# A change to a kernel

A Trainium2 kernel in Tile. Each change is traced through the code before it is run; then its result is given, and at the end why.

## The inputs

From the reference program:

~~~python
D_MODEL = 1024
BATCH = 1
SEQ = 1024
DEPTH = 1
POOL_WINDOWS = (2, 4, 8, 16)
N_POOL_GROUPS = len(POOL_WINDOWS)
POOL_WIDTH = D_MODEL
POOL_GROUP = POOL_WIDTH // N_POOL_GROUPS
HEAD_DIM = 64
N_Q_HEADS = D_MODEL // HEAD_DIM
N_KV_HEADS = 2
GQA_GROUP = N_Q_HEADS // N_KV_HEADS
WINDOW = 128
BLOCK = 128
ROPE_DIM = HEAD_DIM // 4
ROPE_THETA = 500000.0
Q_WIDTH = N_Q_HEADS * HEAD_DIM
KV_WIDTH = N_KV_HEADS * HEAD_DIM
D_FF = 2816
CONV_WIDTH = 3
EPS = 1e-6
IN_WIDTH = POOL_WIDTH + Q_WIDTH + 2 * KV_WIDTH + 2 * D_MODEL
DEPTH_2 = 2
CTX_LEN = 256
GRID_W = 64
Q_BLOCK = 128
ROPE_THETA_2 = 10000.0
NORM_EPS = 1e-6
N_MIXERS = 2
GQA_HEADS = 16
GQA_KV_HEADS = 4
GQA_GROUP_2 = GQA_HEADS // GQA_KV_HEADS
GQA_HEAD_DIM = 64
GQA_WIDTH = GQA_HEADS * GQA_HEAD_DIM
GQA_KV_WIDTH = GQA_KV_HEADS * GQA_HEAD_DIM
GQA_IN_COLS = 2 * GQA_KV_WIDTH + 2 * GQA_WIDTH
GQA_CTX_COLS = 2 * GQA_KV_WIDTH
MLA_HEADS = 16
MLA_NOPE = 64
MLA_ROPE = 32
MLA_V = 64
MLA_Q_LORA = 384
def setup_inputs(seed=0):
    out = dict(first_inputs(seed))
    for name, value in second_inputs(seed + 1).items():
        if name != "x":
            out[name + "_2"] = value
    return out
def setup_inputs(seed=0):
    import zlib
    import numpy as np
    out = dict(_drawn_inputs(seed))
    spreads = {}
    factors = {'b_gate': 2.956,
     'q_norm': 8.0,
     'k_norm': 8.0,
     'sinks': 8.0,
     'conv_b': 4.179,
     'ctx_2': 8.0,
     'c_ctx_2': 4.734,
     'l0_b_mod_2': 8.0,
     'l0_norm_2': 8.0,
     'l0_q_norm_2': 8.0,
     'l0_k_norm_2': 8.0,
     'l1_b_mod_2': 8.0,
     'l1_norm_2': 8.0,
     'l1_kv_a_norm_2': 8.0,
     'l1_q_a_norm_2': 8.0,
     'l1_w_q_b_2': 5.495,
     'l1_q_norm_2': 8.0,
     'l1_k_nope_norm_2': 8.0,
     'l1_k_rope_norm_2': 8.0}
    for name, (base, spread) in spreads.items():
        noise = np.random.default_rng([zlib.crc32(name.encode()), seed]).standard_normal(out[name].shape)
        drawn = base * np.exp(spread * noise) if base else spread * noise
        out[name] = __import__('jax').numpy.asarray(drawn.astype(out[name].dtype))
    for name, factor in factors.items():
        out[name] = (out[name] * factor).astype(out[name].dtype)
    return out
~~~

## The kernel

This version passes the check below. Parts that the changes do not touch are left out, as marked.

~~~python
from contextlib import ExitStack, nullcontext
import concourse.bass as bass
import concourse.tile as tile
from concourse import mybir
from concourse.masks import make_identity
F32 = mybir.dt.float32
F32R = mybir.dt.float32r
BF16 = mybir.dt.bfloat16
I32 = mybir.dt.int32
AF = mybir.ActivationFunctionType
ALU = mybir.AluOpType
AX = mybir.AxisListType
PSUM = bass.MemoryType.PSUM
DRAM = bass.MemoryType.DRAM
P = 128
D = 1024
S = 1024
L = 256
KD = D // P
EPS = 1e-6
NEG = -1.0e30
FF = 2816
# ... lines 23 to 30 stand in the diff
    ("n1", 8), ("b1q", 64), ("b1k", 64), ("sink", 16), ("bgate", 16), ("pscale", 8),
    ("n2", 8), ("cw", 132), ("cb", 44), ("l0n", 8), ("l0b", 24), ("l1n", 8), ("l1b", 24),
]
SMALL2 = [
    ("l0q", 64), ("l0qp", 64), ("l0k", 64), ("l0kp", 64),
]
SMALL3 = [
    ("kva", 256), ("qa", 384), ("l1q", 96), ("l1qp", 32), ("kr", 32), ("krp", 32), ("kn", 64),
]
class Unit:
    def __init__(self):
        self.pts = {}
class Kernel:
    def __init__(self, ctx, tc, I, out, dbg=None):
        self.ctx, self.tc, self.nc, self.I, self.out = ctx, tc, tc.nc, I, out
# ... lines 46 to 52 left out
    def pri(self, key):
        n = CFG[2]["pri"].get(key)
        return self.tc.high_priority(n) if n else nullcontext()
    def t(self, pool, tag, shape, dt, bufs):
        self.n += 1
        return pool.tile(list(shape), dt, tag=tag, name=f"{tag}_{self.n}", bufs=bufs)
    def w2(self, tag, bufs, n=512, dt=F32):
        return self.t(self.B, tag, (P, n), dt, bufs)
    def sm(self, n, dt=F32):
        return self.t(self.SM, f"sm{n}", (P, n), dt, 24 if n <= 8 else 8)
    def ps(self, tag, dt=F32, shape=(P, 512)):
        return self.t(self.G, tag, shape, dt, self.gbufs[tag])
    def dram(self, name, shape, dt=F32):
        return self.DR.tile(list(shape), dt, tag=name, name=name, bufs=1)
    def load(self, dst, src):
        with self.tc.issue_after(self.pin.ins) if self.pin else nullcontext():
            return self.nc.sync.dma_start(dst, src)
    def store(self, dst, src, key):
        queue = self.nc.gpsimd if key in CFG[2]["sq"] else self.nc.sync
# ... lines 72 to 75 left out
    def split(self, hi, lo, src):
        self.nc.scalar.copy(hi, src)
        self.nc.vector.tensor_tensor(lo, src, hi.bitcast(F32), op=ALU.subtract)
    def high(self, e, hi, src):
        if e == "A":
            self.nc.scalar.copy(hi, src)
        else:
            self.engine(e).tensor_scalar(hi, src, 1.0, 1.0, ALU.mult, ALU.mult)
    def engine(self, e):
        return self.nc.gpsimd if e == "P" else self.nc.vector
    def load_w(self, src, n, tag="w"):
        with self.pri("w"):
            return self.load_w_(src, n, tag)
    def load_w_(self, src, n, tag="w"):
# ... lines 90 to 93 left out
        hi = self.t(pool, tag + "h", (P, size), F32R, nh)
        lo = self.t(pool, tag + "l", (P, size), F32R, nh)
# ... lines 96 to 98 left out
        eng = nc.gpsimd if self.wlo and self.nw % self.wlo == 0 else nc.vector
        eng.tensor_tensor(lo[:, :n], raw[:, :n], hi[:, :n].bitcast(F32), op=ALU.subtract)
        return hi, lo
    def load_wk(self, src, K, width, tag="w"):
        per = self.wb[tag][0] // width
        out = []
        for k0 in range(0, K, per):
            kk = min(per, K - k0)
            hi, lo = self.load_w(src[:, k0 * width:(k0 + kk) * width], kk * width, tag)
# ... lines 108 to 116 left out
    def proj_fm(self, w, x, evac, order, K=KD, tag="GF", wtag="w"):
# ... lines 118 to 180 left out
    def norm_apply_(self, rb, xs, n, outs, scale, shift=None, step=512, spare=()):
        nc = self.nc
        tag, bufs = self.nh
        for c in range(0, n, step):
            cs = slice(c, min(n, c + step))
            for k in range(KD):
                hi, lo = (a[:, cs] for a in outs(k))
                h = self.w2(tag, bufs)[:, :cs.stop - c]
                nc.vector.scalar_tensor_tensor(h, xs(k)[:, cs], scale(k), rb[:, cs], ALU.mult, ALU.mult)
                if shift is None:
                    nc.scalar.copy(hi, h)
                    eng = nc.gpsimd if k in spare else nc.vector
# ... lines 193 to 203 left out
        for nm, w in parts:
            self.so[nm] = tile_[:, o:o + w]
            o += w
    def setup(self):
        nc, tc, ctx = self.nc, self.tc, self.ctx
# ... lines 209 to 216 left out
        self.identr = c([P, P], F32R, "identr")
# ... lines 218 to 227 left out
    def transpose_blocks(self, src, dst, tag, evac="act"):
        nc = self.nc
        for g0 in range(0, len(src), 4):
            g = min(4, len(src) - g0)
            pt = self.ps(tag, F32R)
            for i in range(g):
                nc.tensor.transpose(pt[:, i * P:(i + 1) * P], src[g0 + i], self.identr)
            s = pt[:, :g * P].bitcast(F32)
            d = dst[g0 // 4]
            if len(d.shape) == 3:
                s = s.rearrange("p (g j) -> p g j", g=g)
            if evac == "act":
                nc.scalar.copy(d, s)
            else:
                nc.vector.tensor_copy(d, s)
    def rope_tables_b1(self):
        nc, I = self.nc, self.I
# ... lines 245 to 259 left out
        parts = (6.28125, 0.00193500518798828125, 3.019915981956753e-07)
        half_pi, lim = 1.5707963705062866, 3.1415925
        for i, quarter in enumerate((0.0, 0.25)):
# ... lines 263 to 278 left out
    def head_norm(self, ps, nh, d, post, tag="q"):
# ... lines 280 to 289 left out
    def partial_rope_b1(self, qn, gain, t0, nh):
        nc = self.nc
        qg = self.w2("qa", 2)[:, :2 * nh * 64]
# ... lines 293 to 301 left out
        for a0, a1 in ((0, 8), (8, 0)):
# ... lines 303 to 309 left out
    def block1(self):
        nc, tc, I = self.nc, self.tc, self.I
# ... lines 312 to 320 left out
        self.T = op("T1", "right")
# ... lines 322 to 327 left out
        K = [[self.t(self.KV, f"K{kv}{p}", (P, S), F32R, 1) for p in range(2)] for kv in range(2)]
        V = [self.t(self.KV, f"V{kv}", (P, 8, 64), F32, 1) for kv in range(2)]
# ... lines 330 to 338 left out
        def make_h(rb, xs):
            H = [(self.t(self.H, "h", (P, 512), F32R, 16), self.t(self.H, "h", (P, 512), F32R, 16))
# ... lines 341 to 345 left out
        X = [x_first(k) for k in range(KD)]
        H = make_h(self.norm_stats(lambda k: X[k], 512, "GX"), lambda k: X[k])
        self.rope_tables_b1()
        for c in range(2):
# ... lines 350 to 367 left out
            for i, (ch, u) in enumerate(units):
                q1 = stage.pop(i)()
# ... lines 370 to 372 left out
                for j in range(2):
                    t = 2 * u + j
                    back = self.window_front(ch, 4 * c + t, q1[:, 4 * j:4 * j + 4], K[ch // 2], V[ch // 2])
# ... lines 376 to 387 left out
            if c == 0:
                X = {}
# ... lines 390 to 393 left out
                H = make_h(rb, xs)
# ... lines 395 to 399 left out
    def advance(self, gens, n):
        while gens and n:
            try:
                next(gens[0])
                n -= 1
            except StopIteration:
                gens.pop(0)
    def out_b1(self):
# ... lines 408 to 410 left out
        Y = {}
# ... lines 412 to 436 left out
        nc, I = self.nc, self.I
# ... lines 438 to 464 left out
        nc, tc, I = self.nc, self.tc, self.I
# ... lines 466 to 468 left out
        T = op("T2", "right")
# ... lines 470 to 475 left out
        tiles = {}
# ... lines 477 to 532 left out
    def keys_b1(self, c, xtm, K, V):
        nc = self.nc
        w = self.load_wk(self.I["w_kv"], KD, 256, "v")
        for t0 in (4 * c, 4 * c + 2):
# ... lines 537 to 539 left out
            kc = self.w2("qb", 2)[:, :256]
            nc.scalar.copy(kc.rearrange("p (t c) -> p t c", t=2), pv[:, :, 0:128])
            kn = self.head_norm(kc, 4, 64, 1.0)
            kg = self.partial_rope_b1(kn, self.so["b1k"], t0, 2)
# ... lines 544 to 553 left out
    def queries_b1(self, xtm, w, t0):
# ... lines 555 to 557 left out
        qg = self.partial_rope_b1(qn, self.so["b1q"], t0, 4)
        hl = self.t(self.T, "qs", (P, 8, 2, 64), F32R, 2)
        self.split(hl[:, :, 0, :], hl[:, :, 1, :], qg.rearrange("p (h j) -> p h j", h=8))
        def rest():
            q1 = self.t(self.T, "q1", (P, 8, P), F32R, 2)
# ... lines 563 to 567 left out
    def pool_branch(self, c, g, xfm, carry, before):
        nc, I = self.nc, self.I
        win = WINDOWS[g]
        ph, us, sums, tps = [], [], [], []
# ... lines 572 to 583 left out
        def window_sums(j):
            cur = us[j]
            sh = 1
            while sh < win:
                nx = self.t(self.T, "u", (P, 528), F32, 4)
                lo = 2 * sh - 1
# ... lines 590 to 633 left out
    def attn_gate(self, c, g, xfm, bt):
        nc = self.nc
        tas = []
        def evac(m, _, ps):
            ta = self.w2("tp", 4)
            nc.scalar.activation(ta, ps, AF.Tanh, bias=self.bg2[:, 8 + m:9 + m], scale=0.5)
            tas.append(ta)
# ... lines 641 to 650 left out
    def window_front(self, ch, n, q1, K, V):
        with self.pri("wf"):
            return self.window_front_(ch, n, q1, K, V)
    def window_front_(self, ch, n, q1, K, V):
# ... lines 655 to 658 left out
        for hp in range(2):
            ps = self.ps("GS")
            for j in range(2):
                for part in range(2):
                    self.score = nc.tensor.matmul(ps[:, j * 256:(j + 1) * 256], lhsT=q1[:, 2 * hp + j],
                                                  rhs=K[part][:, k0 * P:k0 * P + 256], start=part == 0,
                                                  stop=part == 1)
            nc.vector.tensor_tensor(p[:, 2 * hp:2 * hp + 2, :], ps.rearrange("p (h j) -> p h j", h=2),
                                    mk.unsqueeze(1).to_broadcast([P, 2, 256]), op=ALU.add)
        nm = self.sm(4)
        nc.vector.tensor_reduce(nm, p, axis=AX.X, op=ALU.max, negate=True)
        nm2 = self.sm(4)
        nc.vector.tensor_tensor(nm2, nm, self.nsink[:, 4 * ch:4 * ch + 4], op=ALU.min)
        es = self.sm(4)
        nc.vector.tensor_tensor(es, nm2, self.so["sink"][:, 4 * ch:4 * ch + 4], op=ALU.add)
        es2 = self.sm(4)
        nc.scalar.activation(es2, es, AF.Exp)
        sums = self.sm(4)
        for h in range(4):
            nc.scalar.activation(p[:, h], p[:, h], AF.Exp, bias=nm2[:, h:h + 1], accum_out=sums[:, h:h + 1])
        tot = self.sm(4)
        nc.vector.tensor_tensor(tot, sums, es2, op=ALU.add)
        rs = self.sm(4)
# ... lines 682 to 686 left out
        def back(bt, blk):
            po = self.ps("GO")
            order = (0, 2, 1, 3)
            for kt in kts:
                tp = self.ps("GX")
                for j, h in enumerate(order):
                    nc.tensor.transpose(tp[:, j * P:(j + 1) * P], p[:, h, kt * P:(kt + 1) * P], self.ident)
                pt = self.t(self.T, "pt", (P, 512), F32, 3)
                nc.scalar.copy(pt, tp)
                for a in range(2):
                    nc.tensor.matmul(po[64 * a:64 * a + 64, 0:256], lhsT=V[:, k0 + kt],
# ... lines 698 to 747 stand in the diff
        sums = self.t(self.T, "sums", (P, 2, 16), F32, 2)
        self.nc.gpsimd.memset(sums, 0.0)
        return sums
    def attn_select(self):
        nc = self.nc
        e = self.t(self.T, "rt", (16, 2, P), F32, 1)[:, 0, 0:8]
        nc.vector.tensor_tensor(e, self.ident[0:16, 0:8], self.ident[0:16, 8:16], op=ALU.add)
        self.sel = self.t(self.T, "sel", (16, 4, 2, 64), F32R, 1)
        for a in range(2):
            nc.vector.tensor_copy(self.sel[:, :, a], e.rearrange("c (m a) -> c m a", a=2)[:, :, a:a + 1]
                                  .to_broadcast([16, 4, 64]))
    def attn_finish(self, sums, order, o, y):
        nc = self.nc
        tot = self.sm(16)
        nc.vector.tensor_tensor(tot, sums[:, 0], sums[:, 1], op=ALU.add)
        rs = self.sm(16)
        nc.vector.reciprocal(rs, tot)
        hl = self.t(self.T, "rhl", (P, 2, 2, 4, 2), F32R, 1)
        src = rs.rearrange(order, a=2, i=2)
        nc.vector.tensor_scalar(hl[:, :, 0], src, 0.5, None, ALU.mult)
        nc.vector.scalar_tensor_tensor(hl[:, :, 1], src, 0.5, hl[:, :, 0].bitcast(F32), ALU.mult, ALU.subtract)
        yield
        pt = self.ps("GX", F32R)
        for i in range(2):
            nc.tensor.transpose(pt[0:16, i * P:(i + 1) * P], hl[:, i].rearrange("p b m a -> p (b m a)"), self.identr)
        rt = self.t(self.T, "rt", (16, 2, P), F32R, 1)
        nc.scalar.copy(rt, pt[0:16, 0:256].bitcast(F32).rearrange("p (i j) -> p i j", i=2))
        yield
        for i in range(2):
            pb = self.ps("GX")
# ... lines 778 to 780 left out
            cs = slice(512 * i, 512 * i + 512)
# ... lines 782 to 784 left out
    def probs(self, u, k0, kk, js):
        with self.pri("p"):
            return self.probs_(u, k0, kk, js)
    def probs_(self, u, k0, kk, js):
        nc = self.nc
        tp = self.ps("GX")
        for i in range(kk):
            for a, j in enumerate(js):
                o = (i * len(js) + a) * P
                nc.tensor.transpose(tp[:, o:o + P], u.p[j][:, (k0 + i) * P:(k0 + i + 1) * P], self.ident)
        pt = self.t(self.T, "pt", (P, 512), F32, self.ptbufs)
        if self.how[(k0 // 4) * 2 + js[0]] == "A":
            nc.scalar.copy(pt, tp)
        else:
            nc.vector.tensor_copy(pt, tp)
        for i in range(kk):
            for a, j in enumerate(js):
                o = (i * len(js) + a) * P
                u.pts[(k0 + i, j)] = pt[:, o:o + P]
    def values(self, u):
        with self.pri("v"):
            return self.values_(u)
# ... lines 807 to 828 stand in the diff
                self.probs(bu, 0, 4, (int(o[1]),))
            elif o[0] == "b" and bu:
# ... lines 831 to 847 stand in the diff
        o = self.w2(tag, 2)
        ov = o[:, :2 * nh * d].rearrange("p (t h d) -> p t h d", t=2, h=nh)
        t2 = self.w2("qc", 1)
        tv = t2[:, :2 * nh * d].rearrange("p (t h d) -> p t h d", t=2, h=nh)
        bc = lambda a: a[:, t0:t0 + 2].unsqueeze(2).to_broadcast([P, 2, nh, a.shape[-1]])
        nc.vector.tensor_tensor(ov, qn, bc(c), op=ALU.mult)
        q = d // 4
        for a in range(4):
            b = a ^ 1
            nc.gpsimd.tensor_tensor(tv[:, :, :, a * q:(a + 1) * q], qn[:, :, :, b * q:(b + 1) * q],
# ... lines 858 to 860 left out
    def rope_gain(self, pool, cos, sin, g, gp, d, name):
# ... lines 862 to 864 left out
        bc = lambda a: a.unsqueeze(1).to_broadcast([P, 8, d])
# ... lines 866 to 868 left out
    def h_tiles(self, pool, tag, n, bufs):
        out = []
        for _ in range(KD):
            hl = self.t(pool, tag, (P, 2, n), F32R, bufs)
            out.append((hl[:, 0], hl[:, 1]))
# ... lines 874 to 877 left out
    def l0_proj(self, H0, hc, make_h1, pools):
        nc, I = self.nc, self.I
        right, left = pools
        self.K = [[self.t(right, f"k{g}{p}", (P, S), F32R, 1) for p in range(2)] for g in range(4)]
        self.Kc = [self.t(right, f"kc{g}", (P, 2, L), F32R, 1) for g in range(4)]
        self.V = self.t(right, "v", (P, 10, 4, 64), F32, 1)
        qc, qs = self.l0_tabs["q"]
        kc, ks = self.l0_tabs["k"]
        lag = []
        def keys(x, w, t0, ctx):
# ... lines 888 to 891 left out
            if ctx:
                kg = self.w2("qa", 2).rearrange("p (t h d) -> p t h d", t=2, h=4)
                nc.gpsimd.tensor_tensor(kg.rearrange("p t h d -> p (t h) d"), kv.rearrange("p t h d -> p (t h) d"),
                                        self.so["l0k"].unsqueeze(1).to_broadcast([P, 8, 64]), op=ALU.mult)
            else:
                kg = self.axial_rope(kv, kc, ks, t0, 4, 64, "qa")
            src = kg.rearrange("p t h d -> p (t h) d")
            hls = []
            hi = self.t(self.T, "qs", (P, 8, 2, 64), F32R, self.qsbufs)
            lo = self.t(self.T, "qs", (P, 8, 2, 64), F32R, self.qsbufs)
            srcb = src.unsqueeze(2).to_broadcast([P, 8, 2, 64])
            self.split(hi, lo, srcb)
            def rest():
                for g in range(4):
                    for part, hl in enumerate((hi, lo)):
                        dst = self.Kc[g][:, part] if ctx else self.K[g][part][:, t0 * P:(t0 + 2) * P]
                        self.transpose_blocks([hl[:, t * 4 + g].rearrange("p a j -> p (a j)") for t in range(2)],
                                              [dst], "GX")
            lag.append(rest)
        def values(x, w, t0, ctx):
            ps = self.ps("GQ")
            self.pair_tm(ps, x, w, t0, 256)
            kt = 8 if ctx else t0
            pv = ps.rearrange("p (t h d) -> p t h d", t=2, h=4)
            nc.scalar.copy(self.V[:, kt:kt + 2], pv)
        def queries(g):
            def f(x, w, t0, ctx):
                ps = self.ps("GQ")
                self.pair_tm(ps, x, w, t0, 256)
                qn = self.head_norm(ps, 8, 64, 0.125)
                qv = qn.rearrange("p (t h d) -> p t h d", t=2, h=4)
                if ctx:
                    qg = self.w2("qa", 2).rearrange("p (t h d) -> p t h d", t=2, h=4)
                    nc.gpsimd.tensor_tensor(qg.rearrange("p t h d -> p (t h) d"),
                                            qv.rearrange("p t h d -> p (t h) d"),
                                            self.so["l0q"].unsqueeze(1).to_broadcast([P, 8, 64]), op=ALU.mult)
# ... lines 928 to 934 stand in the diff
                                          [q1[:, 0], q1[:, 1]], "GX")
                    t = 8 if ctx else t0
                    self.store(self.q_d[t:t + 2, g].rearrange("t p j -> p t j"), q1.bitcast(F32), "q")
                lag.append(rest)
            return f
        chunks = [("w_k", keys), ("w_v", values)] + [(("w_q", g), queries(g)) for g in range(4)]
        def src(nm):
            return I["l0_" + nm] if isinstance(nm, str) else I["l0_w_q"][nm[1]]
        def tm(units):
            w = self.load_wk(src(chunks[0][0]), KD, 256, "v")
            for i, (_, f) in enumerate(chunks):
                for j, (x, t0, ctx) in enumerate(units):
                    if j == len(units) - 1 and i + 1 < len(chunks):
                        nxt = self.load_wk(src(chunks[i + 1][0]), KD, 256, "v")
                    f(x, w, t0, ctx)
                    while len(lag) > 2:
                        lag.pop(0)()
                w = nxt
        def view(H):
            return lambda k, t: tuple(a[:, (t % 4) * P:(t % 4 + 1) * P] for a in H[k])
        def gate(c, H, fill=lambda: None):
            def evac(m, _, ps):
                n = ps.shape[-1]
# ... lines 958 to 962 left out
            for m in range(8):
                self.proj_fm(lambda m: I["l0_w_g"][m], lambda k, _: H[k], evac, [(m, (c,))], wtag="v")
                while lag:
                    lag.pop(0)()
                fill()
# ... lines 968 to 971 left out
        Y = self.h_tiles(self.HP, "hc", 256, 8)
        gen = [self.l0_ctx(Y)]
        gate(0, H0, lambda: self.advance(gen, CFG[2]["ctx"]))
        H1 = make_h1()
        self.advance(gen, 99)
        out = [self.l0_out(2, lambda k, _: Y[k], lambda: self.w2("x", 2), "GF", "v")]
        self.advance(out, CFG[2]["out"])
        u1 = [(view(H1), 4, False), (view(H1), 6, False)]
        tm(u1)
        gate(1, H1, lambda: self.advance(out, 1))
    def l0_ctx(self, Y):
# ... lines 983 to 985 left out
        def front(i):
            m, t = units[i]
            g, hp = m // 2, m % 2
            if hp == 0 and t == 0:
                self.cq = self.t(self.T, "q1", (P, 2, 512), F32R, 2)
# ... lines 991 to 996 left out
            nm = self.sm(2)
# ... lines 998 to 1000 left out
            for j in range(2):
                nc.scalar.activation(p[:, j], ps[:, j], AF.Exp, bias=nm[:, j:j + 1], accum_out=ss[:, j:j + 1])
            rs = self.sm(2)
# ... lines 1004 to 1007 left out
        def turn(i):
# ... lines 1009 to 1014 left out
            pt = self.w2("qb", 2)
            nc.scalar.copy(pt, tp)
            st[i] = pt
        def back(i):
            m, t = units[i]
            pt = st.pop(i)
            po = self.ps("GQ")[:, 0:P]
            for k in range(2):
                for j in range(2):
                    o = (2 * k + j) * P
                    nc.tensor.matmul(po[64 * j:64 * j + 64], lhsT=self.V[:, 8 + k, m // 2], rhs=pt[:, o:o + P],
                                     start=k == 0, stop=k == 1)
            if t == 0:
                self.co = self.t(self.T, "co", (P, 256), F32, 2)
            nc.vector.tensor_copy(self.co[:, t * P:(t + 1) * P], po)
            if t == 1:
                gs = self.t(self.T, "cg", (P, 256), F32, 2)
                self.load(gs, self.g_d[m, :, S:S + L])
                nc.gpsimd.tensor_tensor(gs, gs, self.co, op=ALU.mult)
                self.split(*Y[m], gs)
        for i in range(len(units) + 2):
# ... lines 1036 to 1039 left out
            if 0 <= i - 2:
                back(i - 2)
            yield
    def l0_attn(self):
        nc, I = self.nc, self.I
        def units():
            for qt in range(8):
                gs = self.t(self.T, "gs", (P, S), F32, 1)
                ins = self.load(gs.rearrange("p (m j) -> p m j", m=8),
                                self.g_d[:, :, qt * P:(qt + 1) * P].rearrange("m p j -> p m j"))
                if qt == CFG[2]["pin"]:
                    pins.append(ins)
                o = self.t(self.T, "oo", (P, S), F32, 2)
                sums = self.attn_sums()
                if qt in (0, 4):
                    Y = [self.t(self.YP, "y", (P, 2, 512), F32R, 8) for _ in range(8)]
                for g in range(4):
                    q1 = self.t(self.T, "q1", (P, 4, P), F32R, 3)
                    nc.gpsimd.dma_start(q1, self.q_d[qt, g].rearrange("p (h j) -> p h j", h=4))
# ... lines 1059 to 1066 stand in the diff
                        def back(po, m=m, gs=gs, o=o, sums=sums, qt=qt, Y=Y):
                            nc.vector.tensor_tensor(o[:, m * P:(m + 1) * P], po, gs[:, m * P:(m + 1) * P], op=ALU.mult)
                            if m < 7:
                                return
                            def y(i, v):
                                v = v.rearrange("p (m j) -> p m j", m=4)
                                sl = slice((qt % 4) * P, (qt % 4 + 1) * P)
                                for k in range(4):
                                    yh, yl = (Y[4 * i + k][:, a, sl] for a in range(2))
                                    self.high(self.eng[0], yh, v[:, k])
                                    self.engine(self.eng[1]).tensor_tensor(yl, v[:, k], yh.bitcast(F32), op=ALU.subtract)
                                    if k % 2:
                                        yield
                            while fills:
                                self.advance(fills, 1)
                            fills.append(self.attn_finish(sums, "p (i m a) -> p i m a", o, y))
                            if qt == 3:
                                fills.append(self.l0_out(0, lambda k, _: (Y[k][:, 0], Y[k][:, 1]), y_x, pin=pins[0]))
                            elif qt == 7:
                                self.Y = Y
                        u.back = back
# ... lines 1088 to 1091 left out
        self.attn_run(units(), lambda: self.advance(fills, 1))
        self.advance(fills, 99)
    def l0_out(self, c, y, x_tile, tag="GX", wtag="w", pin=None):
        nc, I = self.nc, self.I
        gate = self.mod[0][1 if c == 2 else 0]
        def evac(m, _, ps):
            n = ps.shape[-1]
            x = x_tile()[:, :n]
            cs = slice(c * 512, c * 512 + 512)
            self.load(x, I["ctxT"][m] if c == 2 else self.x2_d[m, :, cs])
# ... lines 1102 to 1105 left out
            else:
                self.store(self.x3_d[m, :, cs], x, "x3")
                self.dump("x3", (m, slice(None), cs), x)
# ... lines 1109 to 1113 left out
    def l1_proj(self, H0, hc, make_h1, right, tabs):
        nc, I = self.nc, self.I
        self.KVN = [self.t(right, f"kvn{u}", (P, 4, 256), F32R, 1) for u in range(5)]
        self.KR = self.t(right, "kr", (P, S + L), F32R, 1)
        qn_tiles = {}
        qc, qs, kc, ks = tabs
        def latents(x, w, t0, ctx):
            u = 4 if ctx else t0 // 2
            ss = self.sm(4)
# ... lines 1123 to 1147 left out
            if ctx:
                kg = krs[:, 64:128].rearrange("p (t h d) -> p t h d", t=2, h=1)
                nc.vector.tensor_tensor(kg[:, :, 0], kv[:, :, 0],
                                        self.so["kr"].unsqueeze(1).to_broadcast([P, 2, 32]), op=ALU.mult)
            else:
                kg = self.axial_rope(kv, kc, ks, t0, 1, 32, "qb")
# ... lines 1154 to 1177 left out
        def queries(ch, w, t0):
            ss = self.sm(8)
            pss = []
            for i in range(2):
# ... lines 1182 to 1186 left out
                nc.vector.tensor_reduce(ss[:, 4 * i:4 * i + 4], sq.rearrange("p (h j) -> p h j", h=4),
                                        axis=AX.X, op=ALU.add)
                pss.append(ps)
            r = self.rsqrt(ss, 8, 1.0 / 96, 96.0 ** -0.5)
            qf = self.t(self.T, "qf", (P, 2, 4, 96), F32, 2)
# ... lines 1192 to 1203 left out
        def gate(c, H):
            def evac(m, _, ps):
# ... lines 1206 to 1210 left out
            for m in range(8):
                self.proj_fm(lambda m: I["l1_w_g"][m], lambda k, _: H[k], evac, [(m, (c,))])
                yield
        def half(c, H, extra):
            x = view(H)
            w = self.load_wk(I["l1_w_kr"], KD, 288, "v")
            for xx, t0, ctx in extra:
                latents(xx, w, t0, ctx)
# ... lines 1219 to 1224 left out
            for ch in range(4):
                self.advance(g, CFG[2]["gates"][c][2 * ch])
                w = self.load_wk(I["l1_w_qb"][ch], 3, 384, "v")
                for t0 in (4 * c, 4 * c + 2):
                    queries(ch, w, t0)
                    if t0 == 4 * c:
                        self.advance(g, CFG[2]["gates"][c][2 * ch + 1])
            self.advance(g, 9)
        half(0, H0, [])
        H1 = make_h1()
        half(1, H1, [(view(hc), 0, True)])
    def l1_heads(self, hp):
        nc, I = self.nc, self.I
        K2 = self.t(self.T, "k2", (P, 2, S + L), F32R, 2)
        V2 = self.t(self.T, "v2", (P, 10, 2, 64), F32, 3)
        w = self.load_wk(I["l1_w_kvb"][hp], 2, 256)
        kg = self.t(self.T, "kg", (P, 5, 4, 64), F32, 1)
        ss = self.sm(20)
        for u in range(5):
            ps = self.ps("GX")
# ... lines 1245 to 1249 left out
            nc.scalar.copy(kg[:, u], pv[:, :, 0:64])
            nc.scalar.copy(V2[:, 2 * u:2 * u + 2].rearrange("p t h d -> p (t h) d"), pv[:, :, 64:128])
            sq = self.t(self.T, "ka", (P, 4, 64), F32, 1)
            nc.scalar.activation(sq, kg[:, u], AF.Square)
            nc.vector.tensor_reduce(ss[:, 4 * u:4 * u + 4], sq, axis=AX.X, op=ALU.add)
            yield
        r = self.rsqrt(ss, 20, 1.0 / 64)
        yield
        yield
        def split_k(us):
            hls = []
# ... lines 1261 to 1279 stand in the diff
                hls += split_k((u,))
# ... lines 1281 to 1313 stand in the diff
        self.heads = {}
# ... lines 1315 to 1321 stand in the diff
                K2, V2, Q = self.heads[hp]
                gs = self.t(self.T, "gs", (P, S), F32, 1)
                self.load(gs, self.g1_d[hp])
                o = self.t(self.T, "oo", (P, S), F32, 2)
# ... lines 1326 to 1334 stand in the diff
                    def back(po, qt=qt, o=o, gs=gs, hp=hp, sums=sums):
                        nc.vector.tensor_tensor(o[:, qt * P:(qt + 1) * P], po, gs[:, qt * P:(qt + 1) * P], op=ALU.mult)
                        if qt < 7:
                            return
                        def y(i, v):
                            self.store(self.y1_d[hp, :, 512 * i:512 * i + 512], v, "y1")
                            yield
                        nxt.insert(0, self.attn_finish(sums, "p (i m a) -> p i m a", o, y))
# ... lines 1343 to 1349 stand in the diff
    def l1_out(self):
        nc, I = self.nc, self.I
        Y = {}
        for k in range(KD):
            for c in range(2):
                yf = self.w2("yf", 3)
                self.load(yf, self.y1_d[k, :, c * 512:c * 512 + 512])
                hl = self.t(self.T, "y", (P, 2, 512), F32R, 16)
                self.split(hl[:, 0], hl[:, 1], yf)
                Y[(k, c)] = (hl[:, 0], hl[:, 1])
        gate = self.mod[1][0]
        def evac(m, c, ps):
            cs = slice(c * 512, c * 512 + 512)
            x = self.w2("xr", 3)
            self.load(x, self.x3_d[m, :, cs])
# ... lines 1365 to 1368 left out
def build(tc, I, out, dbg=None, stage=9):
    with ExitStack() as ctx:
        kk = Kernel(ctx, tc, I, out, dbg)
# ... lines 1372 to 1376 left out
        kk.x2_d = kk.dram("x2_d", [KD, P, S])
        kk.wlo = CFG[2]["wlo"][0]
# ... lines 1379 to 1383 left out
        kk.XP = e_x.enter_context(pool("X", "right"))
        kk.X1 = [kk.t(kk.XP, f"x1_{k}", (P, S), F32, 1) for k in range(KD)]
        hp = e_h.enter_context(pool("H2"))
        kk.H2 = [(kk.t(hp, f"h{k}", (P, S), F32R, 1), kk.t(hp, f"l{k}", (P, S), F32R, 1)) for k in range(KD)]
        kk.wlo = CFG[2]["wlo"][1]
        kk.out_b1()
        kk.wlo = CFG[2]["wlo"][2]
# ... lines 1391 to 1393 left out
        hp = e_hl.enter_context(pool("H3"))
        def ctx_load(k):
            x = kk.w2("yf", 3)[:, :L]
            kk.load(x, I["ctxT"][k])
            return x
        kk.HP = hp
        hc = kk.h_tiles(hp, "hc", 256, 8)
        kk.mod_norm(0, 1, ctx_load, L, hc)
        down(0)
        H0 = kk.h_tiles(hp, "h", 512, 8)
# ... lines 1404 to 1426 left out
        kk.T = e_p.enter_context(pool("T3"))
        tb = kk.t(kk.T, "q1", (P, 2, 8, 64), F32, 2)
        kk.load(tb, I["c_rope0"])
        for nm in "qk":
# ... lines 1431 to 1451 left out
        kk.T = e_p.enter_context(pool("T4"))
# ... lines 1453 to 1458 left out
        kk.qt_d = kk.dram("qt_d", [4, 8, P, 384])
# ... lines 1460 to 1467 left out
        hp = e_p.enter_context(pool("H5", "right"))
# ... lines 1469 to 1474 left out
        def make_h(c):
            H = kk.h_tiles(hp, "h", 512, 8)
# ... lines 1477 to 1493 left out
        kk.T = e_p.enter_context(pool("T5"))
# ... lines 1495 to 1508 left out
        kk.T = e_p.enter_context(pool("T6"))
# ... lines 1510 to 1521 left out
        kk.T = e_p.enter_context(pool("T7"))
# ... lines 1523 to 1528 left out
def layout(inp):
# ... lines 1530 to 1561 left out
    w0 = ar["l0_w_in_2"]
# ... lines 1563 to 1574 left out
    parts = {
# ... lines 1576 to 1610 left out
    I = {k: nc.dram_tensor("in_" + k, v.shape, mybir.dt.from_np(v.dtype), kind="ExternalInput").ap()
         for k, v in arrays.items()}
# ... lines 1613 to 1618 left out
~~~

## The check

Each version is built for the chip and then run in the instruction-level simulator with its race detector on. The run must end, and the outputs must be finite and agree with the reference within bounds. A version can fail by a data race, a semaphore race, a deadlock, NaN or inf, wrong values, a read of memory that it has not written, or a refusal by the build. The simulator fills memory that was never written with NaN and refuses most reads of bytes that still belong to an earlier tile. Tile gives a tile its slot at its first write; tiles of one tag take their slots in the order in which the code first writes them, while other ready work may be reordered; a deadlock over slots is found when the kernel is built.

## Change 1, to the kernel above

~~~diff
--- before.py
+++ after.py
@@ -23,8 +23,8 @@
 NFF = FF // P
 FF_CHUNKS = (4, 4, 4, 4, 3, 3)
 WINDOWS = (2, 4, 8, 16)
-CFG = [dict(order="er w0 a0 sr f a1 f e0 e1 b0 f b1 m0 m1 c f", how="ADAAD", p=5, pt=11, eng="PP"),
-       dict(order="er w0 f e0 e1 a0 f a1 b0 sr f m0 b1 f c f m1", how="ADAAD", p=3, pt=11, eng="PPPP"),
+CFG = [dict(order="e0 e1 er f f a0 a1 f b0 b1 c f s", how="ADAAD", p=5, pt=8, eng="PP"),
+       dict(order="e0 e1 er f f a0 a1 f b0 b1 c f s", how="ADAAD", p=4, pt=8, eng="PPPP"),
        dict(step=512, spare=(1, 4, 7), stats=5, ctx=2, out=3, wlo=(3, 2, 4, 3, 3, 3, 0, 4), pri={}, pin=3, hold=(), fill=((2,) * 8, (2,) * 8), gates=((1, 1, 1, 1, 0, 1, 3, 1), (1,) * 8), eng0="DAPD", wv3=(1024, 2, 4), wv2=(512, 4, 6), w0=(512, 3, 4), wv1=(512, 2, 4), w4=(512, 3, 4), w2=(512, 2, 4), sq=("qt", "y1", "q"))]
 RSQRT_MAGIC = float(0x5F1FFFF9)
 SMALL1 = [
@@ -698,50 +698,85 @@
                                      rhs=pt[:, 256 * a:256 * a + 256], start=kt == 0, stop=kt == kts[-1])
             nc.vector.tensor_copy(bt[:, :, blk * P:(blk + 1) * P], po[:, 0:256].rearrange("p (m j) -> p m j", m=2))
         return back
-    def scores_rest(self, u):
+    def edge(self, a, b, kind=mybir.DependencyClass.NoSync):
+        self.tc.add_manual_dep(a, b.name, mybir.DependencyInfo(kind, mybir.DependencyReason.DATA), reason="order")
+    def spine(self, group):
+        bb, edge = self.nc.cur_bb.bb.instructions, self.edge
+        ids = {id(i.ins) for i in group}
+        first, pe = group[0].ins, group[0].ins.engine
+        before = []
+        for i in reversed(bb):
+            if i is self.spine_last:
+                break
+            if i.engine == pe and id(i) not in ids:
+                before.append(i)
+        for i in before:
+            if self.spine_last is not None:
+                edge(i, self.spine_last)
+            edge(first, i)
+        if not before and self.spine_last is not None:
+            edge(first, self.spine_last)
+        for a, b in zip(group, group[1:]):
+            edge(b.ins, a.ins)
+        self.spine_last = group[-1].ins
+    def scores(self, u):
         with self.pri("s"):
-            return self.scores_rest_(u)
-    def scores_rest_(self, u):
-        nc = self.nc
-        np_ = len(u.qs[0])
+            return self.scores_(u)
+    def scores_(self, u):
+        nc = self.nc
         u.sr = self.ps("SR", shape=(P, 2, 256))
-        for j in range(2):
-            for i in range(np_):
-                nc.tensor.matmul(u.sr[:, j], lhsT=u.qs[j][i], rhs=u.k_rest[j][i], start=i == 0, stop=i == np_ - 1)
+        u.s2 = [self.ps("S2", shape=(P, 1024)) for _ in range(2)]
+        u.p = [None, None]
+        for j, (q, k) in enumerate(u.rope):
+            for c in range(2):
+                nc.tensor.matmul(u.s2[j][:, c * 512:(c + 1) * 512], lhsT=q, rhs=k[:, c * 512:(c + 1) * 512],
+                                 start=True, stop=False)
+            mm = nc.tensor.matmul(u.sr[:, j], lhsT=q, rhs=k[:, S:S + L], start=j == 0, stop=False)
+            if j == 0:
+                first = mm.ins
+            else:
+                self.edge(mm.ins, first)
+        group = []
+        parts = ((0, 0), (0, 1), (1, 0))
+        for pieces in zip((4, 0, 1, 2, 3), (0, 1, 2, 3, 4)):
+            for i, (a, b) in enumerate(parts):
+                for j, c in enumerate(pieces):
+                    rows = slice(64 * j, 64 * j + 64)
+                    o = u.sr[:, j] if c == 4 else u.s2[j][:, c * 256:(c + 1) * 256]
+                    group.append(nc.tensor.matmul(o, lhsT=u.q[a][rows], rhs=u.k(b, c)[rows],
+                                                  start=i == 0 and not u.rope,
+                                                  stop=i == 2 and (not u.rope or c in (1, 3) or (c, j) == (4, 1))))
+                    if c == 4 and j == 1 and i == 0:
+                        self.edge(group[-1].ins, rest.ins, mybir.DependencyClass.Sync)
+            if pieces[0] == 4:
+                rest = nc.vector.memset(self.sm(1), 0.0)
+                self.edge(rest.ins, group[-2].ins, mybir.DependencyClass.Sync)
+        return group
+    def maxima(self, u):
+        with self.pri("s"):
+            return self.maxima_(u)
+    def maxima_(self, u):
+        nc = self.nc
         nmb = self.sm(2)
         nc.vector.tensor_reduce(nmb, u.sr, axis=AX.X, op=ALU.max, negate=True)
-        u.nm = [nmb[:, j:j + 1] for j in range(2)]
-        u.s2 = [None, None]
-        u.p = [None, None]
-    def scores_main(self, u, j):
-        with self.pri("s"):
-            return self.scores_main_(u, j)
-    def scores_main_(self, u, j):
-        nc = self.nc
-        np_ = len(u.qs[0])
-        s2 = self.ps("S2", shape=(P, 1024))
-        for c in range(u.n_main // 512):
-            for i in range(np_):
-                nc.tensor.matmul(s2[:, c * 512:(c + 1) * 512], lhsT=u.qs[j][i],
-                                 rhs=u.k_main[j][i][:, c * 512:(c + 1) * 512],
-                                 start=i == 0, stop=i == np_ - 1)
-        nma = self.sm(1)
-        nc.vector.tensor_reduce(nma, s2[:, :u.n_main], axis=AX.X, op=ALU.max, negate=True)
-        nm = self.sm(1)
-        nc.vector.tensor_tensor(nm, nma, u.nm[j], op=ALU.min)
-        u.s2[j] = s2
-        u.nm[j] = nm
+        u.nm = []
+        for j in range(2):
+            nma = self.sm(1)
+            nc.vector.tensor_reduce(nma, u.s2[j], axis=AX.X, op=ALU.max, negate=True)
+            nm = self.sm(1)
+            nc.vector.tensor_tensor(nm, nma, nmb[:, j:j + 1], op=ALU.min)
+            u.nm.append(nm)
     def exp_rest(self, u, j):
         with self.pri("e"):
             return self.exp_rest_(u, j)
     def exp_rest_(self, u, j):
-        u.p[j] = self.t(self.T, "p", (P, 1280), F32, self.pbufs)
         self.nc.scalar.activation(u.p[j][:, u.n_main:u.n_main + 256], u.sr[:, j], AF.Exp, bias=u.nm[j],
                                   accum_out=u.sums[:, 1, u.col + j:u.col + j + 1])
     def exp_main(self, u, j):
         with self.pri("e"):
             return self.exp_main_(u, j)
     def exp_main_(self, u, j):
+        u.p[j] = self.t(self.T, "p", (P, 1280), F32, self.pbufs)
         self.nc.scalar.activation(u.p[j][:, :u.n_main], u.s2[j][:, :u.n_main], AF.Exp, bias=u.nm[j],
                                   accum_out=u.sums[:, 0, u.col + j:u.col + j + 1])
     def attn_sums(self):
@@ -807,22 +842,19 @@
     def values_(self, u):
         nkt = (u.n_main + 256) // P
         po = self.ps("GX")[:, 0:P]
+        group = []
         for kt in range(nkt):
             for j in range(2):
-                self.nc.tensor.matmul(po[64 * j:64 * j + 64], lhsT=u.v(kt, j), rhs=u.pts.pop((kt, j)),
-                                      start=kt == 0, stop=kt == nkt - 1)
-        u.back(po)
-    def attn_step(self, nu, u, bu, vu, fill):
+                group.append(self.nc.tensor.matmul(po[64 * j:64 * j + 64], lhsT=u.v(kt, j), rhs=u.pts.pop((kt, j)),
+                                                   start=kt == 0, stop=kt == nkt - 1))
+        return group, lambda: u.back(po)
+    def attn_step(self, nu, u, bu, fill):
         for o in self.order.split():
             if o == "f":
                 fill()
             elif o == "er" and u:
                 self.exp_rest(u, 0)
                 self.exp_rest(u, 1)
-            elif o == "sr" and nu:
-                self.scores_rest(nu)
-            elif o[0] == "m" and nu:
-                self.scores_main(nu, int(o[1]))
             elif o[0] == "e" and u:
                 self.exp_main(u, int(o[1]))
             elif o[0] == "a" and bu:
@@ -831,17 +863,28 @@
                 self.probs(bu, 4, 4, (int(o[1]),))
             elif o == "c" and bu:
                 self.probs(bu, 8, 2, (0, 1))
-            elif o[0] == "w" and vu:
-                self.values(vu)
+            elif o == "s":
+                group = self.scores(nu) if nu else []
+                back = None
+                if bu:
+                    more, back = self.values(bu)
+                    group += more
+                if group:
+                    self.spine(group)
+                if nu:
+                    self.maxima(nu)
+                if back:
+                    back()
     def attn_cfg(self, c):
         self.order, self.how, self.pbufs, self.ptbufs, self.eng = (c[k] for k in ("order", "how", "p", "pt", "eng"))
     def attn_run(self, units, fill=lambda: None):
-        q = [None] * 4
+        self.spine_last = None
+        q = [None] * 3
         for u in units:
-            q = [u] + q[:3]
+            q = [u] + q[:2]
             self.attn_step(*q, fill)
-        for _ in range(3):
-            q = [None] + q[:3]
+        for _ in range(2):
+            q = [None] + q[:2]
             self.attn_step(*q, fill)
     def axial_rope(self, qn, c, s, t0, nh, d, tag):
         nc = self.nc
@@ -928,7 +971,12 @@
                 else:
                     qg = self.axial_rope(qv, qc, qs, t0, 4, 64, "qa")
                 hl = self.t(self.T, "qs", (P, 8, 2, 64), F32R, self.qsbufs)
-                self.split(hl[:, :, 0, :], hl[:, :, 1, :], qg.rearrange("p t h d -> p (t h) d"))
+                if ctx:
+                    parts = [hl[:, :, i] for i in range(2)]
+                else:
+                    parts = [hl.rearrange("p (m i) a d -> p m i a d", i=2)[:, :, i] for i in range(2)]
+                self.split(*parts, qg.rearrange("p t h d -> p (t h) d") if ctx
+                           else qg.rearrange("p t (m a) d -> p (t m) a d", a=2))
                 def rest():
                     q1 = self.t(self.T, "q1", (P, 2, 512), F32R, 2)
                     self.transpose_blocks([hl[:, i].rearrange("p a j -> p (a j)") for i in range(8)],
@@ -1059,8 +1107,9 @@
                     for hp in range(2):
                         m = 2 * g + hp
                         u = Unit()
-                        u.qs = [[q1[:, 2 * hp + j]] * 2 for j in range(2)]
-                        u.k_main, u.k_rest = [self.K[g]] * 2, [[self.Kc[g][:, i] for i in range(2)]] * 2
+                        u.q, u.rope = [q1[:, 2 * hp + i] for i in range(2)], []
+                        u.k = lambda i, c, g=g: (self.Kc[g][:, i] if c == 4
+                                                 else self.K[g][i][:, c * 256:c * 256 + 256])
                         u.n_main = S
                         u.v = lambda kt, j, g=g: self.V[:, kt, g]
                         u.sums, u.col = sums, 2 * m
@@ -1261,19 +1310,19 @@
             for u in us:
                 rb = r[:, 4 * u:4 * u + 4].unsqueeze(2).to_broadcast([P, 4, 64])
                 self.engine(self.eng[0]).tensor_tensor(kg[:, u], kg[:, u], rb, op=ALU.mult)
-                hl = self.t(self.T, "kc", (P, 4, 2, 64), F32R, 4)
-                self.high(self.eng[1], hl[:, :, 0], kg[:, u])
-                self.engine(self.eng[2]).tensor_tensor(hl[:, :, 1], kg[:, u], hl[:, :, 0].bitcast(F32), op=ALU.subtract)
+                hl = self.t(self.T, "kc", (P, 2, 4, 64), F32R, 4)
+                self.high(self.eng[1], hl[:, 0], kg[:, u])
+                self.engine(self.eng[2]).tensor_tensor(hl[:, 1], kg[:, u], hl[:, 0].bitcast(F32), op=ALU.subtract)
                 hls.append((u, hl))
             return hls
         def stack_k(hls):
             for u, hl in hls:
                 pt = self.ps("GX", F32R)
-                for h in range(2):
+                for i in range(2):
                     for t in range(2):
-                        nc.tensor.transpose(pt[:, (2 * h + t) * P:(2 * h + t + 1) * P],
-                                            hl[:, 2 * t + h].rearrange("p a d -> p (a d)"), self.identr)
-                nc.scalar.copy(K2[:, :, u * 256:(u + 1) * 256], pt.bitcast(F32).rearrange("p (h j) -> p h j", h=2))
+                        nc.tensor.transpose(pt[:, (2 * i + t) * P:(2 * i + t + 1) * P],
+                                            hl[:, i, 2 * t:2 * t + 2].rearrange("p h d -> p (h d)"), self.identr)
+                nc.scalar.copy(K2[:, :, u * 256:(u + 1) * 256], pt.bitcast(F32).rearrange("p (i j) -> p i j", i=2))
         hls = []
         for u in range(8):
             if u < 5:
@@ -1281,33 +1330,31 @@
             if u >= 3:
                 stack_k(hls[u - 3:u - 2])
             yield
-        self.heads[hp] = (K2, V2, [])
-    def l1_queries(self, hp, h):
-        nc = self.nc
-        qf = self.t(self.T, "qh", (P, 8, 96), F32, 1)
-        o = (hp % 2) * 192 + h * 96
-        self.load(qf, self.qt_d[hp // 2, :, :, o:o + 96].rearrange("t p j -> p t j"))
-        qq = [self.t(self.T, "q", (P, 8, P), F32R, 12) for _ in range(3)]
+        self.heads[hp] = (K2, V2)
+    def l1_queries(self, hp):
+        nc = self.nc
+        qf = self.t(self.T, "qh", (P, 8, 2, 96), F32, 1)
+        o = (hp % 2) * 192
+        self.load(qf, self.qt_d[hp // 2, :, :, o:o + 192].rearrange("t p (h j) -> p t h j", h=2))
+        qq = [self.t(self.T, "q", (P, 8, P), F32R, 8) for _ in range(4)]
         parts = []
-        for half in range(2):
-            ts = slice(4 * half, 4 * half + 4)
-            qnp = qf[:, ts, 0:64].unsqueeze(2).to_broadcast([P, 4, 2, 64])
-            qr = qf[:, ts, 64:96].unsqueeze(2).to_broadcast([P, 4, 2, 32])
-            s1 = self.t(self.T, "s1", (P, 4, 2, 64), F32R, 2)
-            s2 = self.t(self.T, "s2", (P, 4, 2, 64), F32R, 2)
-            s3 = self.t(self.T, "s3", (P, 4, 2, 2, 32), F32R, 2)
-            for hi, lo, x in ((s1, s2, qnp), (s3[:, :, :, 0], s3[:, :, :, 1], qr)):
+        for quarter in range(4):
+            ts = slice(2 * quarter, 2 * quarter + 2)
+            s1 = self.t(self.T, "s1", (P, 2, 2, 2, 64), F32R, 4)
+            s3 = self.t(self.T, "s3", (P, 2, 2, 2, 2, 32), F32R, 4)
+            qr = qf[:, ts, :, 64:96].unsqueeze(3).to_broadcast([P, 2, 2, 2, 32])
+            for hi, lo, x in ((s1[:, 0], s1[:, 1], qf[:, ts, :, 0:64]), (s3[:, :, :, :, 0], s3[:, :, :, :, 1], qr)):
                 self.high(self.eng[1], hi, x)
                 self.engine(self.eng[3]).tensor_tensor(lo, x, hi.bitcast(F32), op=ALU.subtract)
-            parts.append((s1, s2, s3))
+            parts.append(([s1[:, i].rearrange("p t h d -> p t (h d)") for i in range(2)]
+                          + [s3[:, :, h].rearrange("p t a b d -> p t (a b d)") for h in range(2)]))
             yield
         for half in range(2):
             ts = slice(4 * half, 4 * half + 4)
-            for i, s in enumerate(parts[half]):
-                v = s.rearrange("p t a d -> p t (a d)") if i < 2 else s.rearrange("p t a b d -> p t (a b d)")
-                self.transpose_blocks([v[:, t] for t in range(4)], [qq[i][:, ts]], "GX")
-                if half == 1 and i == 2:
-                    self.heads[hp][2].append(qq)
+            for i in range(4):
+                self.transpose_blocks([parts[2 * half + t // 2][i][:, t % 2] for t in range(4)], [qq[i][:, ts]], "GX")
+                if half == 1 and i == 3:
+                    self.heads[hp] += (qq,)
                 yield
     def l1_attn(self):
         nc = self.nc
@@ -1315,7 +1362,7 @@
         nxt = []
         self.attn_select()
         eng, self.eng = self.eng, CFG[2]["eng0"]
-        self.advance([self.l1_heads(0), self.l1_queries(0, 0), self.l1_queries(0, 1)], 99)
+        self.advance([self.l1_heads(0), self.l1_queries(0)], 99)
         self.eng = eng
         def units():
             for hp in range(8):
@@ -1326,9 +1373,8 @@
                 sums = self.attn_sums()
                 for qt in range(8):
                     u = Unit()
-                    u.qs = [[q[:, qt] for q in Q[h]] for h in range(2)]
-                    u.k_main = [[K2[:, h, 0:S], K2[:, h, 0:S], self.KR[:, 0:S]] for h in range(2)]
-                    u.k_rest = [[K2[:, h, S:S + L], K2[:, h, S:S + L], self.KR[:, S:S + L]] for h in range(2)]
+                    u.q, u.rope = [Q[i][:, qt] for i in range(2)], [(Q[2 + h][:, qt], self.KR) for h in range(2)]
+                    u.k = lambda i, c, K2=K2: K2[:, i, c * 256:c * 256 + 256]
                     u.n_main = S
                     u.v = lambda kt, h, V2=V2: V2[:, kt, h]
                     u.sums, u.col = sums, 2 * qt
@@ -1343,7 +1389,7 @@
                     u.back = back
                     yield u
                     if qt == 0 and hp < 7:
-                        nxt.extend([self.l1_heads(hp + 1), self.l1_queries(hp + 1, 0), self.l1_queries(hp + 1, 1)])
+                        nxt.extend([self.l1_heads(hp + 1), self.l1_queries(hp + 1)])
                 self.advance(nxt, 99)
         self.attn_run(units(), lambda: self.advance(nxt, 1))
         self.advance(nxt, 99)
~~~

### Trace

1. Hunks in order.
- CFG: the orders become `e0 e1 er f f a0 a1 f b0 b1 c f s`; `p` is 5 and 4 (was 5 and 3), `pt` is 8 (was 11).
- `scores` replaces `scores_rest`/`scores_main`: tags SR and S2, 64-row matmuls, manual edges, a memset on an `sm1` tile. `maxima` holds the reductions; `exp_main` now creates `p`.
- `values` returns its group and a deferred `back`; `attn_step` and `attn_run` go from four live units to three.
- `l0_proj` queries: `hl` is arranged as part-major blocks for latent tokens.
- `l0_attn` units use `u.q`, `u.rope`, `u.k`.
- `split_k`/`stack_k`: `kc` is (P,2,4,64) and K2 is indexed by part.
- `l1_queries`: both heads at once, tags `qh`, `q` (8), `s1` (4), `s3` (4).
- `l1_attn`: new unit fields, one query generator.

2. Do the new PSUM flags lose a partial sum? Block 0 has `u.rope` empty. Piece pair 0 is (4,0). For i=0, `sr[:,0]` and `s2[1][:,0:256]` start, and i=1,2 add. Middle pair (1,2): `s2[0][:,256:512]` starts and clears the bits of a bank whose columns 0:256 are already complete; the data stays. Last pair (3,4): `sr[:,1]` starts after `sr[:,0]` has had i=2. No column receives a later addition after a foreign clear.

3. Block 1 has rope terms. Each 512-column half of S2 starts with `start=True`, and the 256-column pieces then add with start False. `sr[:,0]` starts and clears the bank; `sr[:,1]` uses `start=j == 0`, which is False, so it finds clear bits and overwrites. This needs `sr[:,0]` issued first, and `self.edge(mm.ins, first)` gives that on one in-order engine. All rope matmuls fall in `before`, so `edge(first, i)` puts them ahead of the group. The stops are at c=1, c=3 and (4,1), which are the last writes of each bank: for j=1, c=1 and c=3 end their banks, and for j=0 too. `sr` ends at (4,1).

4. Do two row tiles meet in one bank? The Trainium skill (PSUM) says different row tiles must not write one bank at the same time. Pair 0: row 0 writes SR, row 64 writes S2[1]. Pairs 1 to 3: S2[0] against S2[1]. Pair 4: S2[0] against SR. The only shared bank is SR, with row 0 in pair 0 and row 64 in pair 4. After pair 0 the list ends (j=0,i=2), (j=1,i=2), so `group[-2]` is the last SR write from row 0. The memset waits for it with a Sync edge, and `group[-1]` at c=4, j=1, i=0 waits for the memset. `rest` is bound in trip 0, before its use in trip 4. The completion is therefore waited for. A rope matmul uses all 128 rows, so it shares array rows with either later tile and is not a disjoint row tile.

5. Can the spine form a cycle? `before` holds PE instructions traced after `spine_last` and outside the group; each gets an edge to `spine_last`, and the group's head gets an edge to each. Chain edges run forward in the list, and scores are traced before values. Every edge points backwards in program order. The first call, with `spine_last` None, scans the block and only adds backward edges.

6. Slots in program order. At step k, `e0 e1` writes two `p` tiles for unit k-1 while unit k-2 still holds two: four, against 4 and 5. Five `pt` tiles per unit are consumed by `values` in the same step, against 8. SR and both S2 are rewritten at `s`, after `er` and `e1` read the previous unit. The bank counts are left out, but the old order also kept two S2 tiles across a step. `sm1` takes five per unit, with 24 slots.

7. `gs` has one buffer, and the load for the next qt is traced before the last two backs. Does the spine close a circle? Those backs need their own `po` and the old `gs`; their PE groups depend on no new `gs`. The new `gs` is first needed by a back two steps later. No cycle. `y` with 8 buffers: the qt=4 set is first written after `while fills` drains `l0_out`, so that holds too.

8. Pipeline ends. First trip: nu only; `e0`, `a0` with None fall through harmlessly and `s` gives scores. Third trip: scores of unit 2, values of unit 0. Two drain trips finish units n-2 and n-1. `u.p` exists before `exp_rest`, since `e0 e1` precede `er`.

9. Block 0 layout. Keys are copied with `srcb` broadcast over two, so K[g][part] and `Kc[g][:, part]` hold the same 64 values in rows 0:64 and 64:128. Query block index is 4t+2m+i, holding heads 2m and 2m+1 of part i. `l0_attn` takes `q1[:, 2 * hp + i]`: part i of pair hp. Context queries keep the hi/lo stack that `l0_ctx` uses.

10. Block 1 layout. `kg[:, u]` has index 2t+h. `hl[:, i, 2t:2t+2]` transposes to rows (h d), into columns (i,t), copied to `K2[:, i, u*256...]`. Q[0], Q[1] have rows (h d) for hi, lo. Products hi·hi, hi·lo and lo·hi are summed; lo·lo is dropped, which is tiny beside the rest. Q[2+h] keeps the (a b d) order that KR was matched to before. `qt_d` gives 192 contiguous columns per pair at offset 0 or 192.

11. `self.heads[hp] += (qq,)` runs after `l1_heads` sets the pair, because the generators are advanced in sequence. The three-way unpack is then right. Four `s1` and four `s3` slots hold four quarters; `q` holds 8, four per pair, with pair hp-1 finished scoring before hp+1 is written.

12. Are the operands legal? `s3[:, :, :, :, 0]` has free dims (2,2,2,32). Its outer steps are 256, 128, 64 and fold into one; the source folds t and h (192, 96), leaving three. Whether the builder folds them is not shown; this remains a doubt. The 64-row operands start at the same partition on both sides. `maxima` reads one PSUM input per Vector instruction.

13. Space in block 1: `q` −16 KiB, `qh` +3, `s1/s2` even, `s3` +4, `p` +5, `pt` −6. It shrinks.

14. Weighing: no certain fault is found. The riskiest access is the row-64 write into SR, closed by the two Sync edges around `rest`. The remaining risks are the five-dimensional `s3` operand and the row-tiled float32r rules, on the build side. The forecast is a pass.

Verdict before the run: it passes the check (chance of passing: 75 in 100).

### Result

The version passed the check. It also gave the right result on a Trainium2 chip.

## Why change 1 passed

A near version failed with a data race:

~~~text
PsumBankConflict: PSUM bank conflict (core 0): PE WRITE(SR_4183_18539) and the earlier PE WRITE(SR_4183_18539) both use PSUM bank 0, partitions 0-31, and nothing orders them: the earlier instruction is PE instruction #9226 and engine PE is only synchronized with PE instructions through #9161. PSUM collision: two Tensor Engine matmuls from different row tiles (stationary operands at SBUF partitions 0 and 64, tiling mode 64x128) write the same PSUM bank quadrant (partitions 0-127 and 0-127) without ordering. The PE array runs different row tiles of one tiling mode concurrently; on trn2 this is NRT error 1004 (PSUM_COLLISION) at 4 or more fp32 columns per matmul and silently wrong sums at 1-2 c [cut]
~~~

From that version to this one (the hunks that bear on the fault; 2 others are left out):

~~~diff
--- before.py
+++ after.py
@@ -699,8 +699,8 @@
             nc.vector.tensor_copy(bt[:, :, blk * P:(blk + 1) * P], po[:, 0:256].rearrange("p (m j) -> p m j", m=2))
         return back
+    def edge(self, a, b, kind=mybir.DependencyClass.NoSync):
+        self.tc.add_manual_dep(a, b.name, mybir.DependencyInfo(kind, mybir.DependencyReason.DATA), reason="order")
     def spine(self, group):
-        tc, bb = self.tc, self.nc.cur_bb.bb.instructions
-        edge = lambda a, b: tc.add_manual_dep(
-            a, b.name, mybir.DependencyInfo(mybir.DependencyClass.NoSync, mybir.DependencyReason.DATA), reason="spine")
+        bb, edge = self.nc.cur_bb.bb.instructions, self.edge
         ids = {id(i.ins) for i in group}
         first, pe = group[0].ins, group[0].ins.engine
@@ -732,8 +732,12 @@
                 nc.tensor.matmul(u.s2[j][:, c * 512:(c + 1) * 512], lhsT=q, rhs=k[:, c * 512:(c + 1) * 512],
                                  start=True, stop=False)
-            nc.tensor.matmul(u.sr[:, j], lhsT=q, rhs=k[:, S:S + L], start=True, stop=False)
+            mm = nc.tensor.matmul(u.sr[:, j], lhsT=q, rhs=k[:, S:S + L], start=j == 0, stop=False)
+            if j == 0:
+                first = mm.ins
+            else:
+                self.edge(mm.ins, first)
         group = []
         parts = ((0, 0), (0, 1), (1, 0))
-        for pieces in zip((0, 1, 4, 2, 3), (0, 1, 2, 3, 4)):
+        for pieces in zip((4, 0, 1, 2, 3), (0, 1, 2, 3, 4)):
             for i, (a, b) in enumerate(parts):
                 for j, c in enumerate(pieces):
@@ -741,5 +745,11 @@
                     o = u.sr[:, j] if c == 4 else u.s2[j][:, c * 256:(c + 1) * 256]
                     group.append(nc.tensor.matmul(o, lhsT=u.q[a][rows], rhs=u.k(b, c)[rows],
-                                                  start=i == 0 and not u.rope, stop=i == 2))
+                                                  start=i == 0 and not u.rope,
+                                                  stop=i == 2 and (not u.rope or c in (1, 3) or (c, j) == (4, 1))))
+                    if c == 4 and j == 1 and i == 0:
+                        self.edge(group[-1].ins, rest.ins, mybir.DependencyClass.Sync)
+            if pieces[0] == 4:
+                rest = nc.vector.memset(self.sm(1), 0.0)
+                self.edge(rest.ins, group[-2].ins, mybir.DependencyClass.Sync)
         return group
     def maxima(self, u):
~~~

The place most easily broken is the SR tile, one PSUM bank written from both row tiles: `rows = slice(64 * j, 64 * j + 64)` puts head 0 at partition 0 and head 1 at 64, and both write `u.sr` when `c == 4`. The deciding rule is on the PSUM skill page and in the message: TensorE writes from different row tiles of one tiling mode must not hit one bank quadrant unordered, and queue order does not order them.

The near version used `zip((0, 1, 4, 2, 3), (0, 1, 2, 3, 4))`, with only NoSync edges. Its message names two PE writes of one SR tile from row tiles 0 and 64, the later synchronized only through #9161 while the earlier is #9226.

Here head 0 writes SR in trip 0 and head 1 in trip 4. `self.edge(rest.ins, group[-2].ins, mybir.DependencyClass.Sync)` makes the Vector memset wait for head 0's last SR matmul, and head 1's first one waits for `rest`. S2 tiles are separate per head, so no other bank is written from both row tiles inside the score group.

A second repair stands in the rope matmuls. `start=True` for both `sr` halves, as in the near version, would clear head 0's bits, and its next addition would likely overwrite the rope term (inferred: the near version's message reports only the collision). `start=j == 0` plus the edge to `first` prevents that.

The trace in hindsight. The forecast was right. Step 4 decided it: it found SR as the only bank both row tiles write, identified `group[-2]` as head 0's last SR write, and followed both Sync edges. Step 3 rightly covered the shared clear of the rope matmuls. Step 4's remark that a rope matmul "is not a disjoint row tile" was reasoned, without a stated rule. Step 12's doubt over folding the `s3` operand is settled by the build accepting it. The row-tiled float32r doubt of step 14 is settled by the pass and the chip run. Step 10 relies on KR's layout, and step 9 on `l0_ctx`, both in left-out lines.

To carry over. When matmuls are split into 64-row tiles of one tiling mode, list every PSUM bank quadrant that both row tiles write and require a completion wait or an explicit drain between them, since issue order is not enough. Where two accumulations share that bank, also check which `start` clears the other's bits.
